# A change to a kernel

A Trainium2 kernel in raw Bass. Each change is traced through the code before it is run; then its result is given, and at the end why.

## The inputs

From the reference program:

~~~python
D_MODEL = 2048
BATCH = 1
SEQ = 256
DEPTH = 1
HEAD_DIM = 128
NSA_HEADS = 8
NSA_KV_HEADS = 2
NSA_GROUP = NSA_HEADS // NSA_KV_HEADS
CMP_BLOCK = 32
CMP_STRIDE = 16
SEL_BLOCK = 64
N_SEL = 16
WINDOW = 512
SEL_QUERY_BLOCK = 64
FORCE_BONUS = 1e4
DSA_HEADS = 8
KV_LATENT = 256
IDX_HEADS = 4
IDX_DIM = 64
DSA_TOPK_MAX = 256
QUERY_BLOCK = 128
GMLP_GROUPS = 8
GMLP_GROUP_DIM = 128
GMLP_WIDTH = GMLP_GROUPS * GMLP_GROUP_DIM
GMLP_CHUNK = 128
N_BRANCHES = 3
BRANCH_WIDTH = D_MODEL // 2
KV_COLS = NSA_KV_HEADS * HEAD_DIM
IN_SPLITS = (NSA_HEADS * HEAD_DIM,
             KV_COLS, KV_COLS,
             KV_COLS, KV_COLS,
             KV_COLS, KV_COLS,
             NSA_HEADS * 3,
             DSA_HEADS * HEAD_DIM,
             KV_LATENT,
             IDX_HEADS * IDX_DIM,
             IDX_DIM,
             IDX_HEADS,
             2 * GMLP_WIDTH,
             N_BRANCHES * D_MODEL)
IN_COLS = sum(IN_SPLITS)
N_GROUPS = 4
EXPERTS_PER_GROUP = 4
~~~

The reference program's inputs, by name, type and shape:

~~~text
x: float32 [1, 256, 2048]
w_in: float32 [1, 2048, 12380]
cmp_w1: float32 [1, 2, 4096, 128]
cmp_w2: float32 [1, 2, 128, 128]
cmp_pe: float32 [1, 2, 32, 128]
w_uk: float32 [1, 8, 256, 128]
w_uv: float32 [1, 8, 256, 128]
kv_norm_g: float32 [1, 256]
gmlp_ln_g: float32 [1, 1024]
gmlp_ln_b: float32 [1, 1024]
gmlp_w_s: float32 [1, 8, 128, 128]
gmlp_b_s: float32 [1, 8, 128]
w_branch: float32 [1, 3, 1024, 2048]
w_out: float32 [1, 2048, 2048]
ln1_g: float32 [1, 2048]
ln1_b: float32 [1, 2048]
router_group_w: float32 [1, 2048, 4]
router_group_b: float32 [1, 4]
router_expert_w: float32 [1, 2048, 16]
router_expert_b: float32 [1, 16]
expert_w_gate: float32 [1, 16, 2048, 512]
expert_w_up: float32 [1, 16, 2048, 512]
expert_w_down: float32 [1, 16, 512, 2048]
ln2_g: float32 [1, 2048]
ln2_b: float32 [1, 2048]
~~~

## The kernel

This version passes the check below. Parts that the changes do not touch are left out, as marked.

~~~python
from contextlib import ExitStack, contextmanager
import numpy as np
import concourse.bass as bass
from concourse import mybir
F32, F32R, I32 = mybir.dt.float32, mybir.dt.float32r, mybir.dt.int32
ALU, ACT, AX = mybir.AluOpType, mybir.ActivationFunctionType, mybir.AxisListType
P = 128
D = 2048
S = 256
T = S // P
KT = D // P
HEADS, KV, HD = 8, 2, 128
GROUP = HEADS // KV
CMP, STRIDE = 32, 16
NC = (S - CMP) // STRIDE + 1
LAT = 256
IH, ID = 4, 64
TOPK = min(256, S // 4)
GG = 8
W = 1024
NB = 3
NG, EG = 4, 4
NE = NG * EG
DE = 512
SLOTS = 64
PASSES = -(-S // SLOTS)
PAIRS = NE // 2
RC = 32
MRAW = 16
MU = 24
ALPHA = 2 ** 0.25
EPS = 1e-5
NEG = -1e30
TAKEN = -3e38
C_QA, C_KC, C_KS, C_KW, C_GN = 0, 1024, 1536, 2048, 2560
C_QB, C_CKV, C_QI, C_KI, C_UV, C_GM = 2584, 3608, 3864, 4120, 4188, 6236
LB = 4
NKI = ID + IH
NGN = HEADS * 3
NSM = NKI + NGN
UNIT = 2048
RAW, SPLIT = 6, 2
QUADS = KT // 4
class Chain:
    def __init__(self, eng, sem):
        self.eng, self.sem, self.n, self.off = eng, sem, 0, 0
    def link(self, ins):
        self.n += 1
        ins.then_inc(self.sem, 1)
        self.eng.wait_ge(self.sem, self.off + self.n)
    @contextmanager
    def loop(self, count, per):
        with self.eng.Fori(0, count) as i:
            n0, off0 = self.n, self.off
            self.off = off0 + i * per
            yield i
            assert self.n - n0 == per, (self.n - n0, per)
            self.off = off0
        self.n = n0 + per * count
def build(nc, A, out):
    offset = [1152]
    made = {}
    def at(name, off, shape, dt=F32):
        return nc.alloc_sbuf_tensor_at(name, shape, dt, offset=off)
    def sb(name, shape, dt=F32):
        size = -(-int(np.prod(shape[1:])) * 4 // 32) * 32
        off = offset[0]
        offset[0] += size
        assert offset[0] <= 229344, (name, offset[0])
        made[name] = off
        return at(name, off, shape, dt)
    with ExitStack() as ctx:
        def sem(name):
            return ctx.enter_context(nc.semaphore(name))
        w_in = A["w_in"][0]
        units = []
        def chunk_units(c0):
            for q in range(QUADS):
                src = w_in[q * 512:(q + 1) * 512, c0:c0 + 512].rearrange("(k p) n -> p k n", p=P)
                units.append((src, 4, 512))
        units.append((w_in[:, C_KI:C_KI + NKI].rearrange("(k p) n -> p k n", p=P), KT, NSM))
        chunks = {"small": (0, 0)}
        def chunk(name, c0):
            chunks[name] = (len(chunks), len(units))
            chunk_units(c0)
# ... lines 86 to 103 left out
        NCH = len(chunks)
        UB = QUADS + 2
        BR = [2, 0, 1]
        U1 = U0 + NB * 4 * UB
        assert UB % RAW == 0 and UB % SPLIT == 0
        def last(name):
            return chunks[name][1] + QUADS - 1
# ... lines 111 to 123 left out
        ident = sb("ident", [P, P])
# ... lines 125 to 143 left out
        bst, bag = sb("bst", [P, T, 4, 6]), sb("bag", [P, T, 2])
# ... lines 145 to 148 left out
        XP = CMP * KV * NC
# ... lines 150 to 176 left out
        mhi, mlo = at("mhi", O2, [P, KT, S], F32R), at("mlo", made["qaT"], [P, KT, S], F32R)
        xr = at("xr", made["xlo"], [P, T, D])
# ... lines 179 to 182 left out
        xT = at("xT", made["sig"], [P, 4, S])
# ... lines 184 to 191 left out
        def carve(which, name, shape, dt=F32):
            off = small[which]
            small[which] += -(-int(np.prod(shape[1:])) * 4 // 32) * 32
            return at(name, off, shape, dt)
# ... lines 196 to 198 left out
        wsl, lgT = carve(0, "wsl", [P, S], F32R), carve(0, "lgT", [P, S])
        assert small[0] <= made["ksT"] + 8192
        before, ones = carve(1, "before", [P, P]), carve(1, "ones", [P, P])
        iota64, iota4 = carve(1, "iota64", [P, SLOTS]), carve(1, "iota4", [P, NG])
        wr, br = carve(1, "wr", [P, KT, RC]), carve(1, "br", [P, NG + NE])
# ... lines 204 to 208 left out
        sel, comb, pos = (carve(1, n, [P, T, NE]) for n in ("sel", "comb", "pos"))
        cnt, runs = carve(1, "cnt", [P, PASSES]), carve(1, "runs", [P, 4], I32)
        warm, tot = carve(1, "warm", [P, 4]), carve(1, "tot", [P, T, NE])
        fold = carve(1, "fold", [P, NG + NE])
# ... lines 213 to 218 left out
        main = [ctx.enter_context(nc.psum_tensor(f"main{j}", [P, 2, 512], F32)) for j in range(2)]
        att = ctx.enter_context(nc.psum_tensor("att", [P, 4, 512], F32))
        def sems(names):
            return (sem(n) for n in names.split())
        landed = [sem(f"landed{j}") for j in range(RAW)]
        hi_done, lo_done, unit_used = sems("hi_done lo_done unit_used")
        chunk_out = sem("chunk_out")
        step_free = sem("step_free")
        pch, ach, dch = sems("pch ach dch")
# ... lines 228 to 236 left out
        p_ps, p_out, o_ps, o_hi, att_free = sems("p_ps p_out o_ps o_hi att_free")
        uk_in = [sem(f"uk_in{j}") for j in range(4)]
        kv_ps, kh_out, vh_out = sems("kv_ps kh_out vh_out")
        m_ps, m_hi, m_lo, xr_in, out_free = sems("m_ps m_hi m_lo xr_in out_free")
        l1_in, l1_var, l1_std, l1_mul, z_ok, acc_ok, gb_in, gb_ps, gb_out = sems(
            "l1_in l1_var l1_std l1_mul z_ok acc_ok gb_in gb_ps gb_out")
        wr_in, br_in, gw_ok, gs_ok, gs_ps, t_ps, t_out, lt_ps, lt_out, r_ps = sems(
            "wr_in br_in gw_ok gs_ok gs_ps t_ps t_out lt_ps lt_out r_ps")
        moe_const, sel_ok, eg_in, eg_out, ed_in, ed_out, pos_ps, np_ok = sems(
            "moe_const sel_ok eg_in eg_out ed_in ed_out pos_ps np_ok")
        mlanded = [sem(f"mlanded{j}") for j in range(MRAW)]
        m_used, hot_ok, cmb_ok, xg_ps, xg_out, ws_t, wsl_out = sems("m_used hot_ok cmb_ok xg_ps xg_out ws_t wsl_out")
        silu_ok, h_ok, ht_ps, ht_out, y_ps, y_out, sc_ps, sc_free, y_hi, y_lo = sems("silu_ok h_ok ht_ps ht_out y_ps y_out sc_ps sc_free y_hi y_lo")
        l2_in, l2_var, l2_std, l2_mul, z2_ok, centred, out_ok, out_ok_p, out_done = sems(
            "l2_in l2_var l2_std l2_mul z2_ok centred out_ok out_ok_p out_done")
        def view(tensor, slot, k, n):
            return tensor[:, slot, 0:k * n].rearrange("p (k n) -> p k n", n=n)
        def expert_unit(r, pair):
            e = pair * 2 + r % 2
            if r < 4 * QUADS:
                q, name = r // 4, ("expert_w_gate", "expert_w_up")[r % 4 // 2]
                rows = A[name][0, bass.ds(e, 1), q * 512:(q + 1) * 512, :]
                return rows.rearrange("a (p k) f -> p a (k f)", p=P)
            kf = (r - 4 * QUADS) // 2
            return A["expert_w_down"][0, bass.ds(e, 1), kf * P:(kf + 1) * P, :].rearrange("a p d -> p a d")
        blocks = [(n // 4, slice(n % 4 * 512, (n % 4 + 1) * 512)) for n in range(4 * T)]
        POOL_OUT, DVE_OUT = blocks[:3], blocks[3:]
        def moe_loads(sp):
            def load(r, pair, turn):
                slot = r % MRAW
                if turn is not None:
                    sp.wait_ge(m_used, turn)
                dst = mraw[slot][:].unsqueeze(1)
                sp.dma_start(dst, expert_unit(r % MU, pair)).then_inc(mlanded[slot], 16)
            def pair_of(m, r, ahead=0):
                return (m * 2 + r // MU + 2 * ahead + (PAIRS if r % MU >= 4 * QUADS else 0)) % PAIRS
            sp.wait_ge(unit_used, U1)
            for r in range(MRAW):
                if 4 <= r < 4 + RAW:
                    sp.wait_ge(lo_done, U1 + 11 + r - 4)
                if r == 4 + RAW:
                    sp.wait_ge(unit_used, U1 + 4 * QUADS)
                load(r, r // MU, None)
            sp.wait_ge(np_ok, 3)
            more = sp.value_load(runs[0:1, 2:3], min_val=PAIRS // 2 - 1, max_val=PAIRS // 2 * PASSES - 1)
            with sp.Fori(0, more) as m:
# ... lines 283 to 286 left out
            for r in range(MRAW, 2 * MU):
                load(r, PAIRS - 2 + r // MU, more * (2 * MU) + r - MRAW + 1)
            sp.wait_ge(acc_ok, 1)
            sp.dma_start(l2g[:], A["ln2_g"].to_broadcast([P, D])).then_inc(l2_in, 16)
            sp.dma_start(l2b[:], A["ln2_b"].to_broadcast([P, D])).then_inc(l2_in, 16)
        def moe_pe(pe, residual_T, route):
            residual_T(3)
            route(3)
            pe.wait_ge(lt_out, 1)
            for t in range(T):
                ins = pe.matmul(main[0][:, 1, t * 32:t * 32 + NG + NE], lgT[:, t * P:(t + 1) * P], fold[:],
                                start=(t == 0), stop=True, skip_group_check=True)
            ins.then_inc(r_ps, 1)
            pe.wait_ge(sel_ok, 1)
            pe.wait_ge(moe_const, 2)
            r_ = main[1][:, 0, :]
            flat = sel[:].rearrange("p t e -> p (t e)")
            pe.matmul(r_[:, 0:T * NE], before[:], flat, start=True, stop=True, skip_group_check=True)
            pe.matmul(r_[:, T * NE:2 * T * NE], ones[:], flat, start=False, stop=True,
                      skip_group_check=True).then_inc(pos_ps, 1)
            pe.wait_ge(np_ok, 1)
            pe.wait_ge(z_ok, T)
            def landed_unit(turn, r):
                value = 16 * (r // MRAW + 1)
                pe.wait_ge(mlanded[r % MRAW], value if turn is None else value + turn * (16 * (2 * MU // MRAW)))
            def gather(q):
                for k in range(4 * q, 4 * q + 4):
                    for t in range(T):
                        ins = pe.matmul(att[:, q, k % 4 * P:(k % 4 + 1) * P], xr[:, t, k * P:(k + 1) * P], hot[:, t, :],
                                        start=(k % 4 == 0 and t == 0), stop=(t == 1), skip_group_check=True)
                ins.then_inc(xg_ps, 1)
            def scatter(c, before):
                pe.wait_ge(y_lo, before * 4 + c + 1)
                for t in range(T):
                    n = 2 * c + t
                    if n >= 2:
                        pe.wait_ge(sc_free, before * 8 + n)
                    rows = wsl[:, t * P:(t + 1) * P]
                    pe.matmul(main[1][:, n % 2, :], rows, yhi[:, c % 2, :], start=True, stop=False)
                    pe.matmul(main[1][:, n % 2, :], rows, ylo[:, c % 2, :], start=False, stop=True).then_inc(sc_ps, 1)
            def step(turn, r0, m):
                def gate_up(q):
# ... lines 329 to 341 left out
                def put(c):
                    if turn is not None:
                        scatter(c, m - 1)
# ... lines 345 to 355 left out
                pe.wait_ge(cmb_ok, 1 + m)
                pe.wait_ge(sc_free, 1 + m * 8)
                for t in range(T):
                    pe.transpose(main[1][:, 1, t * P:(t + 1) * P], hot[:, t, :], ident[:])
# ... lines 360 to 373 left out
                for f in range(DE // P):
# ... lines 375 to 378 left out
                    for c in range(4):
                        for a in range(2):
# ... lines 381 to 386 left out
                            elif f == DE // P - 1 and a == 1:
                                ins.then_inc(y_ps, 1)
            pe.wait_ge(sc_free, 1)
            step(None, 0, 0)
            pe.wait_ge(np_ok, 3)
            more = pe.value_load(runs[0:1, 2:3], min_val=PAIRS // 2 - 1, max_val=PAIRS // 2 * PASSES - 1)
            with pe.Fori(0, more) as turn:
# ... lines 394 to 396 left out
            for n, (t, cols) in enumerate(blocks):
                if t == 0:
                    pe.wait_ge(y_out, 1 + n)
                if n >= 2:
                    pe.wait_ge(sc_free, more * 16 + 8 + n)
                pe.matmul(main[1][:, n % 2, :], wsl[:, t * P:(t + 1) * P].bitcast(F32), ysb[:, cols],
                          start=True, stop=True).then_inc(sc_ps, 1)
        def act_tail(act, copy_T):
            copy_T(2)
            act.activation(warm[:, 0:1], rowok[:], ACT.Sqrt)
            copy_T(3)
            act.wait_ge(l1_var, 1)
            act.activation(rstd[:], bag[:, :, 1], ACT.Sqrt).then_inc(l1_std, 1)
            act.wait_ge(lt_ps, 1)
            act.activation(lgT[:], att[:, 3, 0:S], ACT.Copy).then_inc(lt_out, 1)
            act.wait_ge(l1_mul, 1)
            for t in range(T):
                act.activation(xr[:, t, :], xr[:, t, :], ACT.Identity, bias=nmr[:, t:t + 1],
                               scale=rstd[:, t:t + 1]).then_inc(z_ok, 1)
            act.activation(warm[:, 1:2], rowok[:], ACT.Exp)
            act.wait_ge(eg_in, 1)
# ... lines 418 to 420 left out
            act.activation(warm[:, 2:3], rowok[:], ACT.Silu)
            act.wait_ge(np_ok, 4)
            less = act.value_load(runs[0:1, 3:4], min_val=PAIRS - 1, max_val=PAIRS * PASSES - 1)
            def pair_step(m, final):
# ... lines 425 to 431 left out
                act.activation(wsl[:], main[1][:, 1, 0:S], ACT.Copy)
                act.activation(wc[:], main[1][:, 1, S:S + 2], ACT.Copy).then_inc(wsl_out, 1)
                act.wait_ge(m_used, 4 * QUADS + m * MU)
                for j in range(2):
                    cols = slice(j * 256, (j + 1) * 256)
                    act.activation(hh[:, cols], main[0][:, 0, cols], ACT.Silu).then_inc(silu_ok, 1)
                for j in range(2):
                    act.wait_ge(ht_ps, 1 + j + m * 2)
# ... lines 440 to 463 left out
            act.activation(rstd[:, 1:2], bag[:, 1, 1:2], ACT.Sqrt).then_inc(l2_std, 1)
            for n, (t, cols) in enumerate(POOL_OUT):
                act.wait_ge(out_ok_p, n + 1)
                act.dma_start(out[0, t * P:(t + 1) * P, cols], acc[:, t, cols]).then_inc(out_done, 16)
        def dve_moe(dve, ch):
            link = ch.link
            dve.wait_ge(r_ps, 1)
            dve.wait_ge(moe_const, 3)
            psl = main[0][:, 1, 0:64].rearrange("p (t n) -> p t n", t=T)[:, :, 0:NG + NE]
            for t in range(T):
                ins = dve.scalar_tensor_tensor(lg[:, t, :], psl[:, t, :], rstd[:, t:t + 1], ein[:, t, :], ALU.mult, ALU.add)
            link(ins)
            rows = T * (1 + NG)
            def fours(x):
                return x[:].rearrange("p t (r e) -> p (t r) e", e=4)
            def each(x):
                return x[:].rearrange("p t r -> p (t r)")
            io4 = iota4[:].unsqueeze(1).to_broadcast([P, rows, 4])
            def first_max(dst, x, top):
                link(dve.tensor_reduce(each(top), fours(x), AX.X, ALU.max))
                link(dve.tensor_tensor(fours(dst), fours(x), each(top).unsqueeze(2).to_broadcast([P, rows, 4]), ALU.is_equal))
                link(dve.tensor_tensor(fours(dst), fours(dst), io4, ALU.mult))
                link(dve.tensor_reduce(each(tmin), fours(dst), AX.X, ALU.min))
                link(dve.tensor_tensor(fours(dst), io4, each(tmin).unsqueeze(2).to_broadcast([P, rows, 4]), ALU.is_equal))
# ... lines 488 to 496 left out
                                        ein[:, t, NG:].rearrange("p (g e) -> p g e", g=NG), ohb[:, t], ALU.mult)
            ins.then_inc(sel_ok, 1)
            link(dve.tensor_tensor(ed4[:], ed4[:], oh1[:, :, 0:NG], ALU.mult))
            dve.tensor_reduce(ed[:], ed4[:], AX.X, ALU.add).then_inc(ed_in, 1)
            dve.wait_ge(pos_ps, 1)
            r_ = main[1][:, 0, :]
            tile_n = r_[:, T * NE:2 * T * NE].rearrange("p (t e) -> p t e", t=T)
            dve.tensor_copy(pos[:, 0, :], r_[:, 0:NE])
            dve.tensor_copy(pos[:, 1, :], r_[:, NE:2 * NE])
            dve.tensor_copy(tot[:], tile_n).then_inc(sc_free, 1)
            dve.wait_ge(sc_free, 1)
            dve.tensor_tensor(pos[:, 1, :], pos[:, 1, :], tot[:, 0, :], ALU.add)
            link(dve.tensor_tensor(tot[:, 0, :], tot[:, 0, :], tot[:, 1, :], ALU.add))
            link(dve.tensor_reduce(cnt[:, 0:1], tot[:, 0, :], AX.X, ALU.max))
            for c in range(1, PASSES):
                ins = dve.tensor_scalar(cnt[:, c:c + 1], cnt[:, 0:1], float(c * SLOTS), float(PAIRS), ALU.is_gt, ALU.mult)
            link(ins)
            link(dve.tensor_reduce(cnt[:, 0:1], cnt[:, 1:PASSES], AX.X, ALU.add))
            for n, (a, b) in enumerate(((0.5, PAIRS / 2), (1.0, PAIRS), (0.5, PAIRS / 2 - 1), (1.0, PAIRS - 1))):
                dve.tensor_scalar(runs[:, n:n + 1], cnt[:, 0:1], a, float(b), ALU.mult, ALU.add).then_inc(np_ok, 1)
            def slots(pair, n):
                for t in range(T):
                    for a in range(2):
                        e = bass.ds(pair * 2 + a, 1) if n is not None else slice(a, a + 1)
                        ins = dve.tensor_scalar(hot[:, t, a * SLOTS:(a + 1) * SLOTS], iota64[:], pos[:, t, e], sel[:, t, e],
                                                ALU.is_equal, ALU.mult)
                ins.then_inc(hot_ok, 1)
            def slot_weights(pair, n):
                for t in range(T):
                    for a in range(2):
                        e = bass.ds(pair * 2 + a, 1) if n is not None else slice(a, a + 1)
                        ins = dve.tensor_scalar(cmb[:, t, a * SLOTS:(a + 1) * SLOTS], iota64[:], pos[:, t, e], comb[:, t, e],
                                                ALU.is_equal, ALU.mult)
                ins.then_inc(cmb_ok, 1)
                dve.wait_ge(cmb_ok, 1 if n is None else n)
                pe_ = pos[:, :, bass.ds(pair * 2, 2) if n is not None else slice(0, 2)]
                dve.tensor_scalar(pe_, pe_, float(-SLOTS), None, ALU.add)
            slots(0, None)
            dve.wait_ge(eg_out, 1)
            link(dve.tensor_reduce(gp[:], eg[:], AX.X, ALU.add))
            link(dve.reciprocal(gp[:], gp[:]))
            dve.wait_ge(ed_out, 1)
            link(dve.tensor_scalar(wt1[:], ed[:], 1.0, None, ALU.add))
            link(dve.reciprocal(wt1[:], wt1[:]))
            link(dve.tensor_tensor(wt1[:], wt1[:], gp[:], ALU.mult))
# ... lines 542 to 565 left out
            dve.wait_ge(acc_ok, 1)
            dve.wait_ge(np_ok, 4)
            less = dve.value_load(runs[0:1, 3:4], min_val=PAIRS - 1, max_val=PAIRS * PASSES - 1)
            def add(m, n, t, cols):
                dve.wait_ge(sc_ps, n + 1 + m * 8)
                dve.tensor_tensor(acc[:, t, cols], acc[:, t, cols], main[1][:, n % 2, :], ALU.add).then_inc(sc_free, 1)
            def gated(m):
                dve.wait_ge(wsl_out, 1 + m)
                for j in range(2):
                    cols = slice(j * 256, (j + 1) * 256)
                    dve.wait_ge(silu_ok, 1 + j + m * 2)
                    dve.scalar_tensor_tensor(hh[:, cols], hh[:, cols], wc[:, 0:1], main[0][:, 1, cols], ALU.mult,
                                             ALU.mult).then_inc(h_ok, 1)
            def put(m):
                for c in range(4):
                    dve.wait_ge(y_hi, 1 + c + m * 4)
                    dve.tensor_tensor(ylo[:, c % 2, :], att[:, c, :], yhi[:, c % 2, :].bitcast(F32),
                                      ALU.subtract).then_inc(y_lo, 1)
                    for b in ([], [0], [1], [2, 3])[c]:
                        for t in range(T):
                            add(m, 2 * b + t, t, slice(b * 512, (b + 1) * 512))
            def final_adds(m):
                for n, (t, cols) in enumerate(blocks):
                    add(m, n, t, cols)
                    if n:
                        statistics(m, n - 1)
                    if n == 5:
                        variance(0)
                    if n == 6:
                        scale(0)
            def statistics(m, n):
                t, cols = blocks[n]
                dve.wait_ge(sc_free, n + 2 + m * 8)
                ins = dve.bn_stats(bst[:, t, n % 4, :], acc[:, t, cols])
                if n % 4 == 3:
                    link(ins)
            def variance(t):
                link(dve.bn_aggr(bag[:, t, :], bst[:, t].rearrange("p a b -> p (a b)")))
                dve.tensor_scalar(bag[:, t, 1:2], bag[:, t, 1:2], EPS, None, ALU.add).then_inc(l2_var, 1)
            def scale(t):
                dve.wait_ge(l2_std, t + 1)
                link(dve.reciprocal(rstd[:, t:t + 1], rstd[:, t:t + 1]))
                if t == 0:
                    dve.scalar_tensor_tensor(nmr[:, t:t + 1], bag[:, t, 0:1], -1.0, rstd[:, t:t + 1], ALU.mult,
                                             ALU.mult).then_inc(l2_mul, 1)
# ... lines 611 to 621 left out
            def second(n):
                t, cols = DVE_OUT[n]
                dve.wait_ge(centred, n + 1)
                dve.scalar_tensor_tensor(acc[:, t, cols], acc[:, t, cols], rstd[:, t:t + 1], l2b[:, cols], ALU.mult,
                                         ALU.add).then_inc(out_ok, 1)
# ... lines 627 to 632 left out
                    second(n - 1)
            second(len(DVE_OUT) - 1)
        def dve_tail(dve, link, lo_at, merged):
            def residual(c):
                if c == 0:
                    dve.wait_ge(xr_in, 16)
                dve.wait_ge(unit_used, U1 + (c + 1) * QUADS)
                cols = slice(c * 512, (c + 1) * 512)
                for t in range(T):
                    ins = dve.scalar_tensor_tensor(xr[:, t, cols].rearrange("p (k m) -> p k m", k=4),
                                                   xres[:, t, cols].rearrange("p (m k) -> p k m", k=4), ALPHA,
                                                   main[(NCH + c) % 2][:, t, :].rearrange("p (m k) -> p k m", k=4),
                                                   ALU.mult, ALU.add)
                ins.then_inc(out_free, 1)
                dve.wait_ge(out_free, c + 1)
                for t in range(T):
                    ins = dve.bn_stats(bst[:, t, c, :], xr[:, t, cols])
                return ins
            for u in range(U1 + 2, U1 + 16):
                lo_at(u)
# ... lines 653 to 656 left out
                if u == U1 + 12:
                    dve.wait_ge(gw_ok, 1)
                    dve.tensor_reduce(sums[:, 0, :], wr[:, :, 0:NG + NE].rearrange("p k n -> p n k"), AX.X, ALU.add)
                    dve.tensor_reduce(sums[:, 1, :], bw[:].rearrange("p k n -> p n k"), AX.X, ALU.add).then_inc(gs_ok, 1)
            dve.wait_ge(gs_ps, 1)
            dve.wait_ge(br_in, 32)
            tot_gb = att[:, 2, 64:64 + 2 * (NG + NE)].rearrange("p (a n) -> p a n", a=2)
            dve.tensor_copy(gbr[:, 0, :], tot_gb[:, 0, :])
# ... lines 665 to 680 left out
        def _(sp):
            def load_x(q):
                cols = slice(q * 512, (q + 1) * 512)
                sp.dma_start(xin[:, :, cols], A["x"][0].rearrange("(t p) d -> p t d", p=P)[:, :, cols]).then_inc(x_in[q], 16)
            for q in range(QUADS):
                load_x(q)
            def load(u, slot, src, k, n, turn=None):
                if turn is None:
                    if u >= RAW:
                        sp.wait_ge(lo_done, u - RAW + 1)
                else:
                    sp.wait_ge(lo_done, turn)
                width = src.shape[-1]
                sp.dma_start(view(raw, slot, k, n)[:, :, 0:width], src).then_inc(landed[slot], 16)
# ... lines 695 to 714 left out
            for dst, name in ((wrg, "router_group_w"), (wre, "router_expert_w")):
                sp.dma_start(dst[:].rearrange("p (q k) n -> p q (k n)", k=4),
                             A[name][0].rearrange("(q p k) n -> p q (k n)", p=P, k=4)).then_inc(wr_in, 16)
            sp.dma_start(br[:, 0:NG], A["router_group_b"].to_broadcast([P, NG])).then_inc(br_in, 16)
            sp.dma_start(br[:, NG:NG + NE], A["router_expert_b"].to_broadcast([P, NE])).then_inc(br_in, 16)
            sp.dma_start(l1g[:], A["ln1_g"].to_broadcast([P, D])).then_inc(l1_in, 16)
            sp.dma_start(l1b[:], A["ln1_b"].to_broadcast([P, D])).then_inc(l1_in, 16)
# ... lines 722 to 735 left out
        def _(pool):
# ... lines 737 to 771 left out
            pool.affine_select(out=before[:], in_=before[:], compare_op=ALU.is_ge, fill=0.0, base=-1,
                               pattern=[[1, P]], channel_multiplier=-1).then_inc(moe_const, 1)
            pool.memset(ones[:], 1.0).then_inc(moe_const, 1)
            pool.iota(iota4[:], pattern=[[1, NG]], base=-8, channel_multiplier=0, allow_small_or_imprecise_dtypes=True)
            pool.iota(iota64[:], pattern=[[1, SLOTS]], base=0, channel_multiplier=0,
# ... lines 777 to 780 left out
            pool.memset(wr[:, :, NG + NE:], 0.0)
            pool.wait_ge(wr_in, 32)
            pool.wait_ge(gb_out, 1)
            for src, n0, n in ((wrg, 0, NG), (wre, NG, NE)):
                pool.tensor_tensor(bw[:, :, n0:n0 + n], src[:], gbT[:, KT:].unsqueeze(2).to_broadcast([P, KT, n]), ALU.mult)
                ins = pool.tensor_tensor(wr[:, :, n0:n0 + n], src[:], gbT[:, 0:KT].unsqueeze(2).to_broadcast([P, KT, n]), ALU.mult)
            ins.then_inc(gw_ok, 1)
            pool.wait_ge(l2_in, 32)
            for n, (t, cols) in enumerate(POOL_OUT):
# ... lines 790 to 792 left out
        N_CONST = 1 + 2 * T + HEADS + 1
        @block.tensor
        def _(pe):
            pe.wait_ge(consts, 1)
            pe.wait_ge(pe_in, 16)
            pe.transpose(att[:, 0, 0:2 * CMP], pein[:], ident[0:2 * CMP, 0:2 * CMP]).then_inc(pe_ps, 1)
            for j in range(KT // 2):
                if j % 2 == 0:
# ... lines 801 to 809 left out
                ins.then_inc(x_ps, 1)
            def mm3(o, ah, al, bh, bl, start, stop, skip=False):
                pe.matmul(o, ah, bh, start=start, stop=False, skip_group_check=skip)
                pe.matmul(o, ah, bl, start=False, stop=False, skip_group_check=skip)
                return pe.matmul(o, al, bh, start=False, stop=stop, skip_group_check=skip)
            def tokens(o, k, t, bh, bl, start, stop, skip=False):
                cols = slice(t * P, (t + 1) * P)
                return mm3(o, xhi[:, k, cols], xlo[:, k, cols], bh, bl, start, stop, skip)
            def features(o, k, wh, wl, start, stop, skip=False):
                return mm3(o, wh, wl, xhi[:, k, :], xlo[:, k, :], start, stop, skip)
            def unit_ready(u):
                pe.wait_ge(lo_done, u + 1)
            def start_chunk(name):
                c = chunks[name][0]
                if c >= 2:
                    pe.wait_ge(chunk_out, c - 1)
                return main[c % 2], chunks[name][1]
# ... lines 827 to 879 left out
            def index_key(u):
                if u == last("ckv"):
                    pe.wait_ge(chunk_out, 1)
                    pe.wait_ge(pe_out, 1)
                    for t in range(T):
                        pe.transpose(att[:, 1, t * P:t * P + NSM], smT[0:NSM, t * P:(t + 1) * P], ident[0:NSM, 0:NSM])
                    for j in range(2):
                        ins = pe.matmul(att[j * ID:(j + 1) * ID, 0, 0:S], ident[0:ID, 0:ID], smT[0:ID, :],
                                        start=True, stop=True)
                    ins.then_inc(ki_ps, 1)
            mixed_chunk("ckv", 256, 0, index_key)
            def index_scores(u):
                if u == chunks["kcvc"][1] + 2:
                    pe.wait_ge(ki_out, 1)
                    pe.wait_ge(chunk_out, 2)
                    for h in range(IH):
                        rows = slice(h % 2 * ID, h % 2 * ID + ID)
                        for q in range(T):
                            ins = pe.matmul(att[:, h, q * P:(1 + 2 * q) * P if q else P],
                                            qiT[rows, h // 2, q * P:(q + 1) * P], kiT[rows, 0:(q + 1) * P],
                                            start=(q == 0), stop=True, skip_group_check=True)
                    ins.then_inc(ix_ps, 1)
            feature_chunk("kcvc", index_scores)
            def latent_T(u):
                if u == last("slc"):
                    pe.wait_ge(c_norm, T)
                    pe.wait_ge(ix_sum, 1)
                    for c in range(LAT // P):
                        for t in range(T):
                            ins = pe.transpose(att[:, 2, (c * T + t) * P:(c * T + t + 1) * P],
                                               ctm[:, t, c * P:(c + 1) * P], ident[:])
                    ins.then_inc(c_ps, 1)
# ... lines 912 to 955 left out
            def spatial(u):
                if u == last("qb1"):
                    pe.wait_ge(v_ok, T)
                    pe.wait_ge(ws_ok, 1)
                    pe.wait_ge(c_out, 1)
                    pe.wait_ge(cc_out, 2)
                    for g in range(GG):
                        for c in range(T):
                            ins = pe.matmul(att[:, g // 2, (g % 2 * T + c) * P:(g % 2 * T + c + 1) * P],
                                            vt[:, c, g * HD:(g + 1) * HD], wsT[:, g, :], start=True, stop=True,
                                            skip_group_check=True)
                    ins.then_inc(mix_ps, 1)
# ... lines 968 to 984 left out
            def transposes(n_done, nsa):
                pe.wait_ge(s_scaled, n_done)
                for a in range(2):
                    for s_ in range(2 if nsa else 1):
                        seg = 2 * a + s_ if nsa else a
                        for blk in range(3):
                            ins = pe.transpose(att[:, seg, blk * P:(blk + 1) * P], sP[:, seg, blk * P:(blk + 1) * P], ident[:])
                        if nsa:
                            ins = pe.transpose(att[0:NC, seg, 3 * P:4 * P], sC[:, a, s_, 0:NC], ident[:])
                ins.then_inc(p_ps, 1)
# ... lines 995 to 1027 left out
            def merged(c):
                pe.wait_ge(step_free, 10 + c)
                for j in (2 * c, 2 * c + 1):
                    if j >= 4:
                        pe.wait_ge(m_lo, j - 3)
                    for kk in range(2):
                        for t in range(T):
                            k = 2 * j + kk
                            ins = pe.transpose(att[:, j % 4, (kk * T + t) * P:(kk * T + t + 1) * P],
                                               acc[:, t, k * P:(k + 1) * P], ident[:])
                    ins.then_inc(m_ps, 1)
            def step(b, i):
# ... lines 1040 to 1042 left out
                for j in range(UB):
                    u = ub + j
                    if j == 0:
                        pe.wait_ge(chunk_out, NCH + it + i)
                    if j == QUADS:
                        pe.wait_ge(step_free, 1 + it + i)
# ... lines 1049 to 1052 left out
                    for kk in range(4):
                        for t in range(T):
# ... lines 1055 to 1057 left out
                            else:
                                k = 4 * (j - QUADS) + kk
                                cols = slice(t * P, (t + 1) * P)
                                ins = mm3(main[y][:, t, :], src[:, 0, k, cols], src[:, 1, k, cols],
                                          wh[:, kk, :], wl[:, kk, :], k == 0, k == HEADS - 1)
                    ins.then_inc(unit_used, 1)
                    if b == 0:
                        if j == 0:
# ... lines 1066 to 1088 left out
            step(2, 3)
            def residual_T(c):
                pe.wait_ge(out_free, c + 1)
                if c:
                    pe.wait_ge(t_out, c)
                for kk in range(4):
                    for t in range(T):
                        k = 4 * c + kk
                        ins = pe.transpose(att[:, kk // 2, (kk % 2 * T + t) * P:(kk % 2 * T + t + 1) * P],
                                           xr[:, t, k * P:(k + 1) * P], ident[:])
                ins.then_inc(t_ps, 1)
            def route(c):
                pe.wait_ge(t_out, c + 1)
                pe.wait_ge(gw_ok, 1)
                for kk in range(4):
                    ins = pe.matmul(att[kk * RC:(kk + 1) * RC, 3, 0:S], wr[:, 4 * c + kk, :], xT[:, kk, :], start=(c == 0),
                                    stop=(c == 3), skip_group_check=True)
                if c == 3:
                    ins.then_inc(lt_ps, 1)
            pe.wait_ge(chunk_out, NCH + 12)
            for c in range(4):
                ps = main[(NCH + c) % 2]
                if c >= 2:
                    pe.wait_ge(out_free, c - 1)
                for q in range(QUADS):
                    u = U1 + c * QUADS + q
                    unit_ready(u)
                    if c == 0:
                        pe.wait_ge(m_lo, 2 * q + 2)
                    wh, wl = view(whi, u % SPLIT, 4, 512), view(wlo, u % SPLIT, 4, 512)
                    for kk in range(4):
                        for t in range(T):
                            k = 4 * q + kk
                            cols = slice(t * P, (t + 1) * P)
                            ins = mm3(ps[:, t, :], mhi[:, k, cols], mlo[:, k, cols], wh[:, kk, :], wl[:, kk, :],
                                      k == 0, k == KT - 1)
                    ins.then_inc(unit_used, 1)
                    if u == U1:
                        merged(3)
                    n = u - U1
                    if n == 4:
                        pe.wait_ge(gb_in, 32)
                        for k in range(4):
                            ins = pe.transpose(att[:, 2, k * 8:(k + 1) * 8], gb[:].rearrange("r (m k) -> r k m", k=4)[:, k, :],
                                               ident[0:2 * QUADS, 0:2 * QUADS])
                        ins.then_inc(gb_ps, 1)
                    if n in (6, 10, 14):
                        residual_T(n // 4 - 1)
                    if n in (8, 12, 15):
                        route((n + 1) // 4 - 2)
                    if n == 13:
                        pe.wait_ge(gs_ok, 1)
                        pe.wait_ge(moe_const, 2)
                        pe.matmul(att[:, 2, 64:64 + 2 * (NG + NE)], ones[:], sums[:].rearrange("p a n -> p (a n)"), start=True,
                                  stop=True).then_inc(gs_ps, 1)
            moe_pe(pe, residual_T, route)
        @block.scalar
        def _(act):
# ... lines 1147 to 1149 left out
            def hi(u, slot, turn=None, n=UNIT, wait=None):
                turn = turn if turn is not None else u // RAW
                act.wait_ge(landed[slot], 16 * (turn + 1))
                if wait is not None:
                    act.wait_ge(unit_used, wait)
                act.activation(whi[:, u % SPLIT, 0:n], raw[:, slot, 0:n], ACT.Copy).then_inc(hi_done, 1)
            def hi_at(u):
                if u == 0:
                    act.wait_ge(gn_in, 16)
                hi(u, u % RAW, n=(KT * NSM if u == 0 else UNIT), wait=u - SPLIT + 1 if u >= SPLIT else None)
            def evacuate(name):
                c, u0 = chunks[name]
                act.wait_ge(unit_used, (u0 + QUADS) if name != "small" else 1)
                ps = main[c % 2]
                flat = lambda ap: ap.rearrange("p a b -> p (a b)")
                if name == "small":
                    act.activation(smT[0:NSM, :], ps[0:NSM, 0, 0:S], ACT.Copy).then_inc(chunk_out, 1)
                elif name == "ckv":
                    act.activation(flat(ctm[:]), ps[:, 1, :], ACT.Copy).then_inc(ach, 1)
                    act.activation(flat(qiT[:]), ps[:, 0, :], ACT.Copy).then_inc(chunk_out, 1)
                elif name == "kcvc":
                    act.activation(flat(kcT[:]), ps[:, 0, :], ACT.Copy)
                    act.activation(flat(vcT[:]), ps[:, 1, :], ACT.Copy).then_inc(chunk_out, 1)
                elif name in ("slc", "win"):
                    k_, v_ = (ksT, vs) if name == "slc" else (kwT, vw)
                    act.activation(flat(k_[:]), ps[:, 0, :], ACT.Copy)
                    act.activation(flat(v_[:]), ps[:, 1, :], ACT.Copy).then_inc(chunk_out, 1)
                elif name[0] == "q":
                    dst = qaT if name[1] == "a" else qbT
# ... lines 1179 to 1196 left out
            def extra(u):
# ... lines 1198 to 1215 left out
                if u == w1u + 5:
                    act.wait_ge(unit_used, w1u + 4)
                    for j in range(2):
                        ins = act.activation(cs[0:LB * KV * NC, j, :], att[0:LB * KV * NC, 3 - 2 * j, :], ACT.Copy)
# ... lines 1220 to 1241 left out
            for j in range(KT // 2):
                act.wait_ge(x_ps, j + 1)
                act.activation(xhi[:, 2 * j:2 * j + 2, :].rearrange("p k s -> p (k s)"),
                               main[j % 4 // 2][:, j % 2, :], ACT.Copy).then_inc(x_hi, 1)
            for u in range(U0):
                hi_at(u)
# ... lines 1248 to 1274 left out
            def merged(c):
                for j in (2 * c, 2 * c + 1):
                    act.wait_ge(m_ps, j + 1)
                    act.activation(mhi[:, 2 * j:2 * j + 2, :].rearrange("p k s -> p (k s)"), att[:, j % 4, :],
                                   ACT.Copy).then_inc(m_hi, 1)
# ... lines 1280 to 1326 left out
            def copy_T(c):
                act.wait_ge(t_ps, c + 1)
                act.activation(xT[:].rearrange("p k s -> p (k s)"), att[:, 0:2, :].rearrange("p a s -> p (a s)"),
                               ACT.Copy).then_inc(t_out, 1)
# ... lines 1331 to 1346 left out
            def lo(u, slot, value, n=UNIT):
                dve.wait_ge(hi_done, value)
                dve.tensor_tensor(wlo[:, u % SPLIT, 0:n], raw[:, slot, 0:n], whi[:, u % SPLIT, 0:n].bitcast(F32),
                                  ALU.subtract).then_inc(lo_done, 1)
            def lo_at(u):
                lo(u, u % RAW, u + 1, KT * NSM if u == 0 else UNIT)
            def qseg(tensor, q):
                return tensor[:, P:3 * P] if q else tensor[:, 0:P]
            def top_rounds(n):
                for _ in range(n):
                    for q in range(T):
                        link(dve.max(top8[:, q, :], qseg(score, q)))
                        link(dve.match_replace(qseg(score, q), top8[:, q, :], qseg(score, q), TAKEN))
# ... lines 1360 to 1511 left out
            def merged(c):
                for j in (2 * c, 2 * c + 1):
                    dve.wait_ge(m_hi, j + 1)
                    dst = (slice(None), slice(2 * j, 2 * j + 2))
                    dve.tensor_tensor(mlo[dst].rearrange("p k s -> p (k s)"), att[:, j % 4, :],
                                      mhi[dst].rearrange("p k s -> p (k s)").bitcast(F32), ALU.subtract).then_inc(m_lo, 1)
# ... lines 1518 to 1558 left out
_INS = ["x", "w_in", "cmp_w1", "cmp_w2", "cmp_pe", "w_uk", "w_uv", "kv_norm_g", "gmlp_ln_g", "gmlp_ln_b", "gmlp_w_s",
        "gmlp_b_s", "w_branch", "w_out", "ln1_g", "ln1_b", "router_group_w", "router_group_b", "router_expert_w",
        "router_expert_b", "expert_w_gate", "expert_w_up", "expert_w_down", "ln2_g", "ln2_b"]
def kernel(**inputs):
# ... lines 1563 to 1568 left out
    for name in _INS:
        a = _np.ascontiguousarray(inputs[name])
        arrays[f"in_{name}_dram"] = a
        args[name] = nc.dram_tensor(f"in_{name}_dram", a.shape, _mybir.dt.from_np(a.dtype), kind="ExternalInput").ap()
    out = nc.dram_tensor("out_dram", (1, S, D), _mybir.dt.float32, kind="ExternalOutput").ap()
# ... lines 1574 to 1577 left out
~~~

## The check

Each version is built for the chip and then run in the instruction-level simulator with its race detector on. The run must end, and the outputs must be finite and agree with the reference within bounds. A version can fail by a data race, a semaphore race, a deadlock, NaN or inf, wrong values, a read of memory that it has not written, or a refusal by the build. The simulator fills memory that was never written with NaN and refuses most reads of bytes that still belong to an earlier tile. The race detector takes semaphore waits and drains, with what follows from them, as order. Queue order serves between TensorE's matmuls and transposes, except in the row-tile case below; on another engine it does not order a compute instruction's write after an earlier compute instruction's read, whatever the distance. It also counts as data races, when nothing orders them, two engines on one PSUM bank and 32-partition quadrant, reads included; two matmuls from different row tiles of one tiling mode into one bank and quadrant; and two Pool instructions in which different Q7 cores both read or both write the same 16 partitions, the cores being counted from each operand's start partition. A wait on an engine's compute instruction covers its earlier compute instructions. Most reads of SBUF or PSUM bytes last written under another tensor's name are refused, padding included.

## Change 1, to the kernel above

~~~diff
--- before.py
+++ after.py
@@ -240,8 +240,8 @@
         m_ps, m_hi, m_lo, xr_in, out_free = sems("m_ps m_hi m_lo xr_in out_free")
         l1_in, l1_var, l1_std, l1_mul, z_ok, acc_ok, gb_in, gb_ps, gb_out = sems(
             "l1_in l1_var l1_std l1_mul z_ok acc_ok gb_in gb_ps gb_out")
-        wr_in, br_in, gw_ok, gs_ok, gs_ps, t_ps, t_out, lt_ps, lt_out, r_ps = sems(
-            "wr_in br_in gw_ok gs_ok gs_ps t_ps t_out lt_ps lt_out r_ps")
+        rt_ok, rs_ok, tt_ps, tt_out, lf_ps, wr_in, br_in, gw_ok, gs_ok, gs_ps, t_ps, t_out, lt_ps, lt_out, r_ps = sems(
+            "rt_ok rs_ok tt_ps tt_out lf_ps wr_in br_in gw_ok gs_ok gs_ps t_ps t_out lt_ps lt_out r_ps")
         moe_const, sel_ok, eg_in, eg_out, ed_in, ed_out, pos_ps, np_ok = sems(
             "moe_const sel_ok eg_in eg_out ed_in ed_out pos_ps np_ok")
         mlanded = [sem(f"mlanded{j}") for j in range(MRAW)]
@@ -290,21 +290,35 @@
             sp.dma_start(l2g[:], A["ln2_g"].to_broadcast([P, D])).then_inc(l2_in, 16)
             sp.dma_start(l2b[:], A["ln2_b"].to_broadcast([P, D])).then_inc(l2_in, 16)
         def moe_pe(pe, residual_T, route):
-            residual_T(3)
-            route(3)
+            bank = main[(NCH + 2) % 2][:, 0, :]
+            lt = bank[:, 0:T * 32].rearrange("p (t n) -> p t n", t=T)[:, :, 0:NG + NE]
             pe.wait_ge(lt_out, 1)
+            pe.wait_ge(out_free, 3)
             for t in range(T):
-                ins = pe.matmul(main[0][:, 1, t * 32:t * 32 + NG + NE], lgT[:, t * P:(t + 1) * P], fold[:],
-                                start=(t == 0), stop=True, skip_group_check=True)
-            ins.then_inc(r_ps, 1)
+                pe.matmul(lt[:, t, :], lgT[:, t * P:(t + 1) * P], fold[:], start=(t == 0), stop=False,
+                          skip_group_check=True)
+            for t in range(T):
+                pe.wait_ge(rs_ok, 1 + t)
+                pe.wait_ge(t_out, 3)
+                for kk in range(4):
+                    k = 12 + kk
+                    ins = pe.transpose(att[:, t, kk * P:(kk + 1) * P], xr[:, t, k * P:(k + 1) * P], ident[:])
+                ins.then_inc(tt_ps, 1)
+            for t in range(T):
+                pe.wait_ge(tt_out, 1 + t)
+                for kk in range(4):
+                    ins = pe.matmul(lt[:, t, :], xT[:, kk, t * P:(t + 1) * P], wr[:, 12 + kk, 0:NG + NE], start=False,
+                                    stop=(kk == 3), skip_group_check=True)
+                ins.then_inc(lf_ps, 1)
             pe.wait_ge(sel_ok, 1)
             pe.wait_ge(moe_const, 2)
             r_ = main[1][:, 0, :]
             flat = sel[:].rearrange("p t e -> p (t e)")
-            pe.matmul(r_[:, 0:T * NE], before[:], flat, start=True, stop=True, skip_group_check=True)
+            pe.matmul(r_[:, 0:T * NE], before[:], flat, start=True, stop=False, skip_group_check=True)
+            pe.matmul(r_[:, NE:T * NE], ones[:], sel[:, 0, :], start=False, stop=True,
+                      skip_group_check=True).then_inc(pos_ps, 1)
             pe.matmul(r_[:, T * NE:2 * T * NE], ones[:], flat, start=False, stop=True,
-                      skip_group_check=True).then_inc(pos_ps, 1)
-            pe.wait_ge(np_ok, 1)
+                      skip_group_check=True).then_inc(r_ps, 1)
             pe.wait_ge(z_ok, T)
             def landed_unit(turn, r):
                 value = 16 * (r // MRAW + 1)
@@ -403,12 +417,15 @@
                           start=True, stop=True).then_inc(sc_ps, 1)
         def act_tail(act, copy_T):
             copy_T(2)
+            act.wait_ge(lt_ps, 1)
+            act.activation(lgT[:], att[:, 3, 0:S], ACT.Copy).then_inc(lt_out, 1)
             act.activation(warm[:, 0:1], rowok[:], ACT.Sqrt)
-            copy_T(3)
+            for t in range(T):
+                act.wait_ge(tt_ps, 1 + t)
+                act.activation(xT[:, :, t * P:(t + 1) * P], att[:, t, :].rearrange("p (k s) -> p k s", s=P),
+                               ACT.Copy).then_inc(tt_out, 1)
             act.wait_ge(l1_var, 1)
             act.activation(rstd[:], bag[:, :, 1], ACT.Sqrt).then_inc(l1_std, 1)
-            act.wait_ge(lt_ps, 1)
-            act.activation(lgT[:], att[:, 3, 0:S], ACT.Copy).then_inc(lt_out, 1)
             act.wait_ge(l1_mul, 1)
             for t in range(T):
                 act.activation(xr[:, t, :], xr[:, t, :], ACT.Identity, bias=nmr[:, t:t + 1],
@@ -467,9 +484,9 @@
                 act.dma_start(out[0, t * P:(t + 1) * P, cols], acc[:, t, cols]).then_inc(out_done, 16)
         def dve_moe(dve, ch):
             link = ch.link
-            dve.wait_ge(r_ps, 1)
+            dve.wait_ge(lf_ps, T)
             dve.wait_ge(moe_const, 3)
-            psl = main[0][:, 1, 0:64].rearrange("p (t n) -> p t n", t=T)[:, :, 0:NG + NE]
+            psl = main[(NCH + 2) % 2][:, 0, 0:64].rearrange("p (t n) -> p t n", t=T)[:, :, 0:NG + NE]
             for t in range(T):
                 ins = dve.scalar_tensor_tensor(lg[:, t, :], psl[:, t, :], rstd[:, t:t + 1], ein[:, t, :], ALU.mult, ALU.add)
             link(ins)
@@ -500,20 +517,7 @@
             dve.tensor_reduce(ed[:], ed4[:], AX.X, ALU.add).then_inc(ed_in, 1)
             dve.wait_ge(pos_ps, 1)
             r_ = main[1][:, 0, :]
-            tile_n = r_[:, T * NE:2 * T * NE].rearrange("p (t e) -> p t e", t=T)
-            dve.tensor_copy(pos[:, 0, :], r_[:, 0:NE])
-            dve.tensor_copy(pos[:, 1, :], r_[:, NE:2 * NE])
-            dve.tensor_copy(tot[:], tile_n).then_inc(sc_free, 1)
-            dve.wait_ge(sc_free, 1)
-            dve.tensor_tensor(pos[:, 1, :], pos[:, 1, :], tot[:, 0, :], ALU.add)
-            link(dve.tensor_tensor(tot[:, 0, :], tot[:, 0, :], tot[:, 1, :], ALU.add))
-            link(dve.tensor_reduce(cnt[:, 0:1], tot[:, 0, :], AX.X, ALU.max))
-            for c in range(1, PASSES):
-                ins = dve.tensor_scalar(cnt[:, c:c + 1], cnt[:, 0:1], float(c * SLOTS), float(PAIRS), ALU.is_gt, ALU.mult)
-            link(ins)
-            link(dve.tensor_reduce(cnt[:, 0:1], cnt[:, 1:PASSES], AX.X, ALU.add))
-            for n, (a, b) in enumerate(((0.5, PAIRS / 2), (1.0, PAIRS), (0.5, PAIRS / 2 - 1), (1.0, PAIRS - 1))):
-                dve.tensor_scalar(runs[:, n:n + 1], cnt[:, 0:1], a, float(b), ALU.mult, ALU.add).then_inc(np_ok, 1)
+            link(dve.tensor_copy(pos[:].rearrange("p t e -> p (t e)"), r_[:, 0:T * NE]))
             def slots(pair, n):
                 for t in range(T):
                     for a in range(2):
@@ -532,6 +536,17 @@
                 pe_ = pos[:, :, bass.ds(pair * 2, 2) if n is not None else slice(0, 2)]
                 dve.tensor_scalar(pe_, pe_, float(-SLOTS), None, ALU.add)
             slots(0, None)
+            dve.wait_ge(r_ps, 1)
+            dve.tensor_copy(tot[:].rearrange("p t e -> p (t e)"), r_[:, T * NE:2 * T * NE]).then_inc(sc_free, 1)
+            dve.wait_ge(sc_free, 1)
+            link(dve.tensor_tensor(tot[:, 0, :], tot[:, 0, :], tot[:, 1, :], ALU.add))
+            link(dve.tensor_reduce(cnt[:, 0:1], tot[:, 0, :], AX.X, ALU.max))
+            for c in range(1, PASSES):
+                ins = dve.tensor_scalar(cnt[:, c:c + 1], cnt[:, 0:1], float(c * SLOTS), float(PAIRS), ALU.is_gt, ALU.mult)
+            link(ins)
+            link(dve.tensor_reduce(cnt[:, 0:1], cnt[:, 1:PASSES], AX.X, ALU.add))
+            for n, (a, b) in enumerate(((0.5, PAIRS / 2), (1.0, PAIRS), (0.5, PAIRS / 2 - 1), (1.0, PAIRS - 1))):
+                dve.tensor_scalar(runs[:, n:n + 1], cnt[:, 0:1], a, float(b), ALU.mult, ALU.add).then_inc(np_ok, 1)
             dve.wait_ge(eg_out, 1)
             link(dve.tensor_reduce(gp[:], eg[:], AX.X, ALU.add))
             link(dve.reciprocal(gp[:], gp[:]))
@@ -636,13 +651,25 @@
             def residual(c):
                 if c == 0:
                     dve.wait_ge(xr_in, 16)
-                dve.wait_ge(unit_used, U1 + (c + 1) * QUADS)
+                if c < 3:
+                    dve.wait_ge(unit_used, U1 + (c + 1) * QUADS)
                 cols = slice(c * 512, (c + 1) * 512)
                 for t in range(T):
+                    if c == 3:
+                        if t == 0:
+                            dve.wait_ge(rt_ok, 1)
+                        else:
+                            dve.wait_ge(unit_used, U1 + 4 * QUADS)
                     ins = dve.scalar_tensor_tensor(xr[:, t, cols].rearrange("p (k m) -> p k m", k=4),
                                                    xres[:, t, cols].rearrange("p (m k) -> p k m", k=4), ALPHA,
                                                    main[(NCH + c) % 2][:, t, :].rearrange("p (m k) -> p k m", k=4),
                                                    ALU.mult, ALU.add)
+                    if c == 3:
+                        ins.then_inc(rs_ok, 1)
+                        dve.wait_ge(rs_ok, t + 1)
+                        ins = dve.bn_stats(bst[:, t, c, :], xr[:, t, cols])
+                if c == 3:
+                    return ins
                 ins.then_inc(out_free, 1)
                 dve.wait_ge(out_free, c + 1)
                 for t in range(T):
@@ -1102,8 +1129,8 @@
                 pe.wait_ge(gw_ok, 1)
                 for kk in range(4):
                     ins = pe.matmul(att[kk * RC:(kk + 1) * RC, 3, 0:S], wr[:, 4 * c + kk, :], xT[:, kk, :], start=(c == 0),
-                                    stop=(c == 3), skip_group_check=True)
-                if c == 3:
+                                    stop=(c == 2), skip_group_check=True)
+                if c == 2:
                     ins.then_inc(lt_ps, 1)
             pe.wait_ge(chunk_out, NCH + 12)
             for c in range(4):
@@ -1116,12 +1143,16 @@
                     if c == 0:
                         pe.wait_ge(m_lo, 2 * q + 2)
                     wh, wl = view(whi, u % SPLIT, 4, 512), view(wlo, u % SPLIT, 4, 512)
-                    for kk in range(4):
-                        for t in range(T):
-                            k = 4 * q + kk
-                            cols = slice(t * P, (t + 1) * P)
-                            ins = mm3(ps[:, t, :], mhi[:, k, cols], mlo[:, k, cols], wh[:, kk, :], wl[:, kk, :],
-                                      k == 0, k == KT - 1)
+                    last_unit = u == U1 + 4 * QUADS - 1
+                    for j in range(4 * T):
+                        kk, t = (j % 4, j // 4) if last_unit else (j // T, j % T)
+                        k = 4 * q + kk
+                        cols = slice(t * P, (t + 1) * P)
+                        ins = mm3(ps[:, t, :], mhi[:, k, cols], mlo[:, k, cols], wh[:, kk, :], wl[:, kk, :],
+                                  k == 0, k == KT - 1)
+                        if last_unit and j == 3:
+                            ins.then_inc(rt_ok, 1)
+                            route(2)
                     ins.then_inc(unit_used, 1)
                     if u == U1:
                         merged(3)
@@ -1134,8 +1165,8 @@
                         ins.then_inc(gb_ps, 1)
                     if n in (6, 10, 14):
                         residual_T(n // 4 - 1)
-                    if n in (8, 12, 15):
-                        route((n + 1) // 4 - 2)
+                    if n in (8, 12):
+                        route(n // 4 - 2)
                     if n == 13:
                         pe.wait_ge(gs_ok, 1)
                         pe.wait_ge(moe_const, 2)
~~~

### Trace

1. The hunks, in order.
- Semaphores: five new names, `rt_ok rs_ok tt_ps tt_out lf_ps`.
- `moe_pe`, head: `residual_T(3)` and `route(3)` go. The logits `lt` move to bank 0 of `main[(NCH + 2) % 2]`. Per-tile transposes write `att[:, t]`, and per-tile router matmuls accumulate onto `lt`.
- `moe_pe`, positions: three matmuls into `r_ = main[1][:, 0, :]`. `pos_ps` now sits on the second and `r_ps` on the third. `pe.wait_ge(np_ok, 1)` is removed.
- `act_tail`: the `lgT` copy moves up. `copy_T(3)` becomes two per-tile copies into `xT`.
- `dve_moe`: it waits on `lf_ps` and reads `psl` from the new bank. One copy of `pos` follows `pos_ps`. The `tot`/`cnt`/`runs` block moves behind `slots(0, None)` and waits on `r_ps`.
- `residual(3)`: done per tile, with `rt_ok`, `unit_used` and `rs_ok`; no fourth `out_free` increment.
- `route`: the group stops at `c == 2`. The last unit runs tile-major and calls `route(2)` after `j == 3`.

2. Last unit of the output projection, `u = U1 + 15`, `c = 3`, `q = 3`. `j = 0..3` gives `t = 0`, `k = 12..15`; `j = 4..7` gives `t = 1`. `main[x]` is `[P, 2, 512]` fp32, so `ps[:, 0]` and `ps[:, 1]` are 2 KiB each, two separate banks. Can VectorE read tile 0 while TensorE writes tile 1? It waits `rt_ok >= 1`, raised by the last matmul into bank 0, and TensorE then writes only bank 1 of that tensor and `att[:, 3]`. Tile 1 waits `unit_used >= U1 + 16`. `ins` is rebound at `j = 7`, so `unit_used` is still raised once, and `route` keeps its own local `ins`. Both reads are covered.

3. `route(2)` waits `t_out >= 3`. Can that cycle? `copy_T(2)` waits `t_ps >= 3`, raised by `residual_T(2)` at `n == 14`, one unit earlier on TensorE. The position of `act_tail` against ScalarE's last `hi` is left out. Unit 15 has already passed `unit_ready`, so its `hi` is done, and no cycle appears in the printed lines. `lt_ps` rises once, from `route(2)`; ScalarE waits 1, copies `att[:, 3, 0:S]` and raises `lt_out`.

4. The `lt` bank last held chunk `c = 2`. Its reader is `residual(2)`, whose last `scalar_tensor_tensor` makes `out_free` 3. `pe.wait_ge(out_free, 3)` orders the overwrite after that read. Accumulation: `start=(t == 0)` clears the bank's bits, columns 0..19 are written, and columns 32..51 overwrite on clear bits. The later `start=False` matmuls add onto both ranges. No other `start=True` matmul touches that bank in between; the transposes go to `att`. Shapes: `xT[:, kk, t*P:(t+1)*P]` is 128 by 128, `wr[:, 12 + kk, 0:20]` is 128 by 20, and the output is 128 by 20, all fp32. That is a legal operand set for TensorE.

5. New transposes and `xT` copies. `att[:, t]` was last read by `copy_T(2)`, and `pe.wait_ge(t_out, 3)` covers that read. `xr[:, t, 1536:2048]` is written by `residual(3)`, covered by `rs_ok >= 1 + t`. ScalarE reads bank `t` after `tt_ps >= 1 + t`, while TensorE writes bank `t + 1`. The write of `xT` must follow `route(2)`'s read of it: `lt_ps` is on that matmul and ScalarE waits on it first. The router matmuls of tile 0 read columns 0..127 of `xT` while ScalarE writes 128..255, which are disjoint bytes. VectorE reads `psl` after `lf_ps >= 2`, so after the final router matmul into that bank.

6. The removed `residual_T(3)` carried `out_free >= 4` and `t_out >= 3`. The removed `route(3)` carried `t_out >= 4` and `gw_ok >= 1`. `gw_ok` is still waited in the earlier `route` calls. Whether an omitted line waits on `out_free >= 4` cannot be told, since `dve_tail` and `act_tail` are partly left out.

7. Position values. Matmul one writes columns 0..31 with `start=True`. Matmul two adds `ones` times `sel[:, 0, :]` onto columns 16..31, whose bits are set; this replaces the old `pos[:, 1] += tot[:, 0]`. Matmul three writes columns 32..63 on cleared bits. The arithmetic equals the old one.

8. Position ordering. All three outputs lie in `main[1][:, 0, :]`, one bank, on all 128 partitions. TensorE issues matmul two with `.then_inc(pos_ps, 1)` and matmul three directly after it, with no wait between. VectorE runs `dve.wait_ge(pos_ps, 1)` and then `tensor_copy(pos, r_[:, 0:T * NE])`. Is the copy ordered against matmul three? The wait covers matmul two and earlier TensorE instructions, not later ones. `dve.wait_ge(r_ps, 1)` comes only after the copy and after `slots(0, None)`. In the other direction TensorE waits on nothing from VectorE before matmul three; `sel_ok` precedes all of this. The columns differ, 0..31 read against 32..63 written. The Trainium skill, "PSUM — Partial Sum Buffer", states that two engines on one bank and 32-partition quadrant collide even at disjoint columns, and that guarding must go by bank. The check counts the same pair as a data race. In the passing code `pos_ps` sat on the last matmul into that bank, which is the cover the change gives up. The lines from the first position matmul to `pe.wait_ge(z_ok, T)`, and from `pos_ps` to the copy, are printed whole. The read and the write therefore have no order on any schedule.

9. The removed `pe.wait_ge(np_ok, 1)`. It ordered the first `step` after VectorE's reads of `r_`. `pe.wait_ge(sc_free, 1)` before `step(None, 0, 0)` still follows the `tot` copy, and a wait on that instruction covers the earlier `pos` copy. The `runs` loads keep their own `np_ok >= 3` and `>= 4` waits, and `np_ok` still rises four times. No deadlock arises from the move either: `r_ps` depends only on `sel_ok` and `moe_const`.

10. Moved `tot` block and `pos` copy on VectorE. The `pos` copy is linked, so `slots` reads `pos` after a semaphore wait. `sc_free >= 1` precedes the add on `tot`. `bn_stats` for `c == 3` follows `rs_ok >= t + 1`. The link count outside loops is unchanged in effect, because `Chain` counts as it goes.

11. Weighing. Steps 2 to 5, 7, 9 and 10 close on printed waits. Step 6 leaves an unseen wait open, which would matter if it names `out_free >= 4`. Step 8 stands on printed lines and holds on every schedule: VectorE's read of `main[1]` bank 0 and TensorE's third matmul into that bank are unordered. The forecast is a data race of the PSUM bank kind, reported at the `pos` copy.

Verdict before the run: it fails with a data race (chance of passing: 5 in 100).

### Result

The version failed with a data race.

~~~text
PsumBankConflict: PSUM bank conflict (core 0): DVE READ(main1) and the earlier PE WRITE(main1) both use PSUM bank 2, partitions 0-31, and nothing orders them: the earlier instruction is PE instruction #4762 and engine DVE is only synchronized with PE instructions through #4761.
Prior Instruction I-4861 :  PE Matmult out=[dt.float32@main1_set+32:[[1024, 128], [1, 32]]] in=[dt.float32@sel_176_set:[[32, 128], [1, 32]], dt.float32@ones_158_set:[[128, 128], [1, 128]]] start_tensor_calc=False stop_tensor_calc=True tile_size=(128, 128) tile_position=(0, 0)  update:S[r_ps]++1
Current Instruction I-7336 : DVE TensorCopy wait:S[pos_ps]>=1 out=[dt.float32@pos_178_set:[[32, 128], [1, 32]]] in=[dt.float32@main1_set:[[1024, 128], [1, 32]]]  update:S[dch]++1
~~~

## Trying a fix

Step 8 found it: PE #4762, the matmul raising `r_ps`, shares bank 2 with the `pos` copy, and `pos_ps` covers only #4761. Totals need another bank, keeping the early copy. `main[0][:, 1]` is free after `sel_ok`, and `sc_free >= 1` guards its reuse.

~~~diff
--- before.py
+++ after.py
@@ -318,5 +318,5 @@
             pe.matmul(r_[:, NE:T * NE], ones[:], sel[:, 0, :], start=False, stop=True,
                       skip_group_check=True).then_inc(pos_ps, 1)
-            pe.matmul(r_[:, T * NE:2 * T * NE], ones[:], flat, start=False, stop=True,
+            pe.matmul(main[0][:, 1, 0:T * NE], ones[:], flat, start=True, stop=True,
                       skip_group_check=True).then_inc(r_ps, 1)
             pe.wait_ge(z_ok, T)
@@ -538,5 +538,5 @@
             slots(0, None)
             dve.wait_ge(r_ps, 1)
-            dve.tensor_copy(tot[:].rearrange("p t e -> p (t e)"), r_[:, T * NE:2 * T * NE]).then_inc(sc_free, 1)
+            dve.tensor_copy(tot[:].rearrange("p t e -> p (t e)"), main[0][:, 1, 0:T * NE]).then_inc(sc_free, 1)
             dve.wait_ge(sc_free, 1)
             link(dve.tensor_tensor(tot[:, 0, :], tot[:, 0, :], tot[:, 1, :], ALU.add))
~~~

The `pos` copy now shares its bank with no later matmul before `sc_free`. `start=True` makes the totals overwrite 32 columns of `main[0][:, 1]`, whose earlier VectorE reads precede `sel_ok`; `step` waits for the copy of the totals. Counts and space stay unchanged. The remaining risk is a second fault later on, in lines left out or from the removed `np_ok` wait, which the first message may have hidden. A pass is likely. Chance of passing: 86 in 100.

The patched version passed the check.

The run confirms the patch, with both lines tested together; the patched version was not run on a chip. It cures the fault: the totals matmul writes another bank, and no wait is added. Nothing of the change is given up, since of TensorE's position matmuls the `pos` copy and `slots(0, None)` still wait only for those that `pos_ps` covers. The second fault that the forecast allowed for did not appear. No other printed place needs mending.

## Why change 1 failed

Two engines on one PSUM bank and 32-partition quadrant collide even at disjoint columns, so the guard must go by bank; the check and the Trainium skill, "PSUM — Partial Sum Buffer", agree. Before the change `pos_ps` sat on the last position matmul into that bank.

A chip could be harmed too (not run): that page reports a collision error and wrong data for colliding reads, though whether the two overlap depends on timing.

The trace in hindsight. Step 8 decided it: its pair is the pair in the message. Step 3 rested partly on the left-out position of `act_tail`, and step 6 left open an unseen wait on `out_free >= 4`. The patched version differs from the failing one only in the third matmul and the `tot` copy, so its run to the end settles both doubts for the simulator. The trace named no second fault, and the run showed none.

To carry over. When a semaphore increment is moved to an earlier matmul so that a PSUM reader can start sooner, list TensorE's later writes up to its next wait that comes after the read, and check that each one into the reader's bank and quadrant is covered by another wait of the reader. Disjoint columns give no cover.
